# A change to a kernel

A Trainium2 kernel in raw Bass. Each change is traced through the code before it is run; then its result is given, and at the end why.

## The inputs

From the reference program:

~~~python
D_MODEL = 2048
BATCH = 1
SEQ = 256
DEPTH = 2
HG_WIDTH = D_MODEL // 4
MLA_WIDTH = D_MODEL // 2
RW_WIDTH = D_MODEL // 4
MIX_WIDTH = HG_WIDTH + MLA_WIDTH + RW_WIDTH
HG_HEAD_DIM = 128
HG_HEADS = HG_WIDTH // HG_HEAD_DIM
HG_CHUNK = 64
MLA_NOPE = 128
MLA_ROPE = 64
MLA_V = 128
MLA_HEADS = MLA_WIDTH // MLA_V
MLA_Q_RANK = 512
MLA_KV_RANK = 256
MLA_QK_DIM = MLA_NOPE + MLA_ROPE
ROPE_THETA = 10000.0
Q_BLOCK = 128
MASK_VALUE = -1e30
RW_HEAD = 64
RW_HEADS = RW_WIDTH // RW_HEAD
RW_W_RANK = 64
RW_A_RANK = 64
RW_V_RANK = 32
RW_G_RANK = 128
RW_GN_EPS = 64e-5
RW_SIZES = (RW_WIDTH, RW_WIDTH, RW_WIDTH, RW_W_RANK, RW_A_RANK, RW_G_RANK)
RW_IN = sum(RW_SIZES)
IN_SIZES = (HG_WIDTH, HG_WIDTH, HG_WIDTH, HG_WIDTH, MLA_Q_RANK, MLA_KV_RANK, MLA_ROPE, RW_IN)
IN_WIDTH = sum(IN_SIZES)
D_FF = ((8 * D_MODEL + 3 * 256 - 1) // (3 * 256)) * 256
RMS_EPS = 1e-6
kernel_name = "hymba_style_hgrn2_mla_rwkv7_hybrid"
~~~

The reference program's inputs, by name, type and shape:

~~~text
x: float32 [1, 256, 2048]
positions: int32 [1, 256]
attn_norm: float32 [2, 2048]
w_in: float32 [2, 2048, 4672]
hg_lower_bounds: float32 [2, 512]
hg_out_norm: float32 [2, 128]
mla_q_a_norm: float32 [2, 512]
mla_w_qb: float32 [2, 512, 1536]
mla_kv_a_norm: float32 [2, 256]
mla_w_kvb: float32 [2, 256, 2048]
mla_q_norm: float32 [2, 192]
mla_k_norm: float32 [2, 192]
rw_mu: float32 [2, 1792]
rw_w0: float32 [2, 512]
rw_w2: float32 [2, 64, 512]
rw_a0: float32 [2, 512]
rw_a2: float32 [2, 64, 512]
rw_g2: float32 [2, 128, 512]
rw_v0: float32 [1, 512]
rw_v1: float32 [1, 512, 32]
rw_v2: float32 [1, 32, 512]
rw_k_k: float32 [2, 512]
rw_k_a: float32 [2, 512]
rw_r_k: float32 [2, 8, 64]
rw_ln_w: float32 [2, 512]
rw_ln_b: float32 [2, 512]
w_o: float32 [2, 2048, 2048]
ffn_norm: float32 [2, 2048]
w_gate_up: float32 [2, 2048, 11264]
w_down: float32 [2, 5632, 2048]
~~~

## The kernel

This version passes the check below. Parts that the changes do not touch are left out, as marked.

~~~python
from contextlib import ExitStack
import numpy as np
import concourse.bass as bass
from concourse import mybir
F32 = mybir.dt.float32
F32R = mybir.dt.float32r
U32 = mybir.dt.uint32
I32 = mybir.dt.int32
ALU = mybir.AluOpType
ACT = mybir.ActivationFunctionType
AX = mybir.AxisListType
P = 128
D = 2048
SEQ = 256
TT = SEQ // P
DEPTH = 2
KT = D // P
CH = 512
# ... lines 19 to 28 left out
RC = 64
NC = SEQ // RC
JC = 4 * NC
# ... lines 32 to 35 left out
MAGIC = 12582912.0
# ... lines 37 to 39 left out
RAW_SLOTS = 4
# ... lines 41 to 50 left out
CONST_COLS = dict(ident=128, hg_masks=8 * 128, attn=384, reset=1024, ones2=128, idst=64, strict_lo=64,
# ... lines 52 to 54 left out
RW_LEVELS = [2, 4, 8, 16, 32]
def offsets(cols):
    at, out = 0, {}
# ... lines 58 to 62 left out
CON, N_CON = offsets(CONST_COLS)
LOR, N_LOR = offsets(LORA_COLS)
def build(nc, stream, x_in, positions, params, consts, lora, gains, rows, out):
    with ExitStack() as ctx:
        def sb(name, shape, dt=F32, on=ctx):
            return on.enter_context(nc.sbuf_tensor(name, shape, dt))
        def sem(name):
            return ctx.enter_context(nc.semaphore(name))
        x = sb("x", [P, TT, D])
        hT_hi = sb("hT_hi", [P, KT, SEQ], F32R)
        hT_lo = sb("hT_lo", [P, KT, SEQ], F32R)
# ... lines 74 to 76 left out
        con = sb("con", [P, N_CON])
# ... lines 78 to 80 left out
        derived = sb("derived", [P, DEPTH, 12])
        rkb = sb("rkb", [P, 4, P])
        cs = sb("cs", [P, 2, TT, 32])
        small = sb("small", [P, 256])
# ... lines 85 to 91 left out
        ARENA = 22528
        arena = sb("arena", [P, ARENA])
        def at(off, *shape):
            n = int(np.prod(shape))
            assert off + n <= ARENA
            v = arena[:, off:off + n]
            if len(shape) == 2:
                return v.rearrange("p (a b) -> p a b", b=shape[1])
            if len(shape) == 3:
                return v.rearrange("p (a b c) -> p a b c", b=shape[1], c=shape[2])
            return v
        RING_END = 8192
# ... lines 104 to 107 left out
        HG_AT = RING_END + 5248 + 4096
        hg_q = at(0, 4, SEQ)
# ... lines 110 to 116 stand in the diff
        hg_diag = at(HG_AT + 1024, 8, P)
        hg_cross = at(HG_AT + 2048, 4, P)
# ... lines 119 to 134 left out
        rT = at(7168, 4, SEQ)
        rkT = kvaT[:, 0, :]
# ... lines 137 to 171 stand in the diff
        def C(name):
            return con[:, CON[name][0]:CON[name][1]]
        ident = C("ident")
        idst = C("idst")
        hg_masks = C("hg_masks").rearrange("p (l t) -> p l t", t=P)
        lev_lo = C("lev_lo").rearrange("p (l t) -> p l t", t=RC)
        def par_of(l, name):
            return par[:, l, PAR[name][0]:PAR[name][1]]
        def lora_of(name):
            return lor[:, LOR[name][0]:LOR[name][1]]
        def over(v, n, m):
            return v.unsqueeze(1).broadcast_to([P, n, m])
# ... lines 184 to 191 stand in the diff
        half_used = sem("half_used")
        plain_used = sem("plain_slot_used")
        acc_free = [sem("acc_even_free"), sem("acc_odd_free")]
        x_updated = sem("x_updated")
        names = {}
        def S(name):
            if name not in names:
                names[name] = sem(name)
            return names[name]
        block = ctx.enter_context(nc.Block())
        def chunk_ends(s4, j):
# ... lines 203 to 209 stand in the diff
                    if j < N_IN + 4:
                        if l or j >= 4:
                            sp.wait_ge(lo_done, 2 * (s0 + j - 3))
# ... lines 213 to 219 left out
                with sp.Fori(0, N_FFN // 4) as i:
                    for j in range(4):
                        sp.wait_ge(lo_done, i * 8 + 2 * (s0 + N_IN + N_O + j - 3))
                        sp.dma_start(raw[:, j, :],
                                     stream[bass.ds(i * 4 + (g0 + FFN_AT + j), 1), :, :].rearrange(
                                         "o p n -> (o p) n")).then_inc(raw_in[j], 16)
            sp.wait_ge(x_updated, 2 * DEPTH)
            sp.dma_start(out.rearrange("(t p) d -> p t d", p=P), x[:, :, :]).then_inc(out_done, 16)
# ... lines 228 to 235 stand in the diff
                if l:
                    pool.wait_ge(S("hg_gate_ready"), l)
                    pool.wait_ge(S("rw_mix_lo"), l)
                    pool.wait_ge(S("hrow_ready"), 4 * l)
                    pool.dma_start(gain[:, :], gains[2 * l:2 * l + 1, :].broadcast_to([P, D])).then_inc(gain_in, 16)
                pool.dma_start(row[:, :], rows[l:l + 1, :].broadcast_to([P, 128 + 9 * ROPE])).then_inc(row_in, 16)
# ... lines 242 to 247 stand in the diff
                ins.then_inc(s, 1)
                act.wait_ge(s, value)
            def split_hi(g4, s4, j, w=CH):
                act.wait_ge(raw_in[j % 4], g4 * 16 + 16 * (j // 4 + 1))
                for hf in range(2):
                    q = 2 * j + hf
# ... lines 254 to 264 stand in the diff
                nc.scalar.activation(small[:, 4:6], small[:, 2:4], ACT.Sqrt).then_inc(S("x_std"), 1)
                for g in range(8):
# ... lines 267 to 283 stand in the diff
                act.wait_ge(S("hg_turned"), 2 * l + 1)
                nc.scalar.activation(hg_q.rearrange("p h t -> p (h t)"), bank(0, 2), ACT.Silu).then_inc(S("hg_q_ready"), 1)
# ... lines 286 to 291 left out
                for h in range(HG_H):
                    nc.scalar.activation(hg_b[:, h, :], hg_sig[:, h, :], ACT.Ln, bias=derived[:, l, h:h + 1],
                                         scale=derived[:, l, 4 + h:5 + h]).then_inc(S("hg_logf"), 1)
                for k in range(8):
                    act.wait_ge(S("hg_exponent"), 8 * l + k + 1)
# ... lines 297 to 303 stand in the diff
                        nc.scalar.activation(small[:, 160:176].rearrange("p (h c) -> p h c", h=4),
                                             hg_b.rearrange("p h (c i) -> p h c i", i=64)[:, :, :, 63],
                                             ACT.Exp).then_inc(S("hg_total_exp"), 1)
# ... lines 307 to 325 left out
                for k in range(6):
                    dst = qaT[:, k, :] if k < 4 else kvaT[:, k - 4, :]
# ... lines 328 to 381 left out
                if l:
# ... lines 383 to 385 left out
                    for j in range(4):
                        nc.scalar.activation(rw_e[0][:, j, :], bank(6, 2)[:, j * SEQ:(j + 1) * SEQ], ACT.Sigmoid,
# ... lines 388 to 393 stand in the diff
                act.wait_ge(S("rw_exponent"), 3 * l + 2)
# ... lines 395 to 409 stand in the diff
                        S("rw_sa_ready"), 1)
                act.wait_ge(S("rw_y_centred"), ev)
                nc.scalar.activation(ysq, yc, ACT.Square).then_inc(S("rw_y_squares"), 1)
# ... lines 413 to 419 stand in the diff
                    split_hi(g4o, s4o, j)
# ... lines 421 to 423 left out
                for pairs in PAIRS:
# ... lines 425 to 435 left out
                    def turned_hi(i, p0):
                        act.wait_ge(S("act_turned"), i + (p0 + 1))
                        dst = act_hi[:, bass.ds(i * 4, 4), :] if not isinstance(i, int) else act_hi[:, 4 * i:4 * i + 4, :]
# ... lines 439 to 451 left out
        def _(dve):
            steps = [0]
            chain = sem("dve_steps")
            def v(ins):
# ... lines 456 to 461 stand in the diff
            tt, ts, stt = nc.vector.tensor_tensor, nc.vector.tensor_scalar, nc.vector.scalar_tensor_tensor
            red, rec, cp = nc.vector.tensor_reduce, nc.vector.reciprocal, nc.vector.tensor_copy
            ADD, SUB, MUL, MAX = ALU.add, ALU.subtract, ALU.mult, ALU.max
# ... lines 465 to 470 left out
            def norm(n):
# ... lines 472 to 479 left out
                for g in range(8):
# ... lines 481 to 520 stand in the diff
                norm(2 * l)
                def store_p(c):
                    w = IN_CHUNKS[c][1]
                    dst = (p_hg[:, :, c * CH:(c + 1) * CH] if c < 4 else p_mla[:, :, 0:512] if c == 4
# ... lines 525 to 532 left out
                for c in range(len(IN_CHUNKS)):
# ... lines 534 to 539 stand in the diff
                dve.wait_ge(row_in, 16 * ev)
# ... lines 541 to 554 left out
                v(tt(hg_kend.rearrange("p h (c i) -> p (h c) i", i=64),
                     b4[:, :, 63:64].broadcast_to([P, JC, 64]), b4, SUB))
# ... lines 557 to 565 stand in the diff
                    v(tt(e[:, :, 0, :], r, b[:, :, 0, :], SUB))
                    vs(tt(e[:, :, 1, :], b[:, :, 1, :], r, SUB), "hg_exponent", 8 * l + k + 1)
                def factors(k):
                    m = HG_LEVELS[k]
                    dve.wait_ge(S("hg_exp"), 8 * l + k + 1)
                    if k < 2:
                        dst, src = ((hg_kend, hg_k), (hg_qbeg, hg_q))[k]
                        v(tt(dst, dst, src, MUL))
                        if k == 1:
# ... lines 575 to 581 stand in the diff
                    dve.wait_ge(S("hg_level_mm"), 8 * l + k + 1)
                    vs(nc.vector.copy_predicated(hg_diag[:, :, :], over(hg_masks[:, k, :], 8, P).bitcast(U32),
                                                 bank(4 + 2 * (k % 2), 2).rearrange("p (n t) -> p n t", n=8)),
                       "hg_masked", 8 * l + k + 1)
# ... lines 586 to 593 left out
                v(cp(hg_q128[:, :, 0:64], hg_qbeg[:, :, 128:192]))
# ... lines 595 to 606 stand in the diff
                dve.wait_ge(S("hg_std"), ev)
# ... lines 608 to 683 left out
                v(nc.vector.memset(pT[:, :, 0:1], 0.0))
# ... lines 685 to 696 stand in the diff
                    v(tt(rw_e[2], v_first[:, :, :], rw_v, SUB))
                    v(tt(rw_e[2], rw_e[2], rw_e[0], MUL))
# ... lines 699 to 704 stand in the diff
                v(tt(rw_kk, rw_kk, rw_e[1], MUL))
                dve.wait_ge(S("rw_a_ready"), 4 * ev)
# ... lines 707 to 714 left out
                b3 = rw_b.rearrange("p j (c i) -> p (j c) i", i=RC)
                v(ts(small[:, 32:48], b3[:, :, RC - 1], 0.5, None, MUL))
                v(tt(b3, b3, along(small[:, 32:48], RC), SUB))
                dve.sem_inc(S("rw_exponent"), 2)
                dve.wait_ge(S("rw_bonus_mm"), ev)
                v(tt(rw_bonus.rearrange(flat), bank(2, 2), rw_v.rearrange(flat), MUL))
# ... lines 721 to 758 stand in the diff
                    if c < NC - 1:
# ... lines 760 to 778 left out
                v(tt(yc, yc, along(small[:, 80:96], RC), MUL))
# ... lines 780 to 793 stand in the diff
                    xs = x[:, :, c * CH:(c + 1) * CH]
                    tt(xs, xs, psum[:, b0:b0 + 2, :], ADD).then_inc(acc_free[b0 // 2], 1)
# ... lines 796 to 852 left out
        def _(pe):
# ... lines 854 to 857 left out
            def slots(s4, js, k0, n_k, b0, lhi, llo, w=CH):
                for n, j in enumerate(js):
                    for hf in range(2):
# ... lines 861 to 863 left out
                        for k2 in range(2):
                            k = k0 + 4 * n + 2 * hf + k2
                            cols = slice(k2 * w, (k2 + 1) * w)
# ... lines 867 to 882 left out
            def heads(fn):
                last = None
# ... lines 885 to 891 stand in the diff
                acc0 = l * (len(IN_CHUNKS) // 2 + 2 + sum(PAIRS) + 4)
# ... lines 893 to 903 left out
                def level(k):
                    if k >= 2:
                        pe.wait_ge(S("hg_masked"), 8 * l + k - 1)
                    if k == 0:
# ... lines 908 to 914 stand in the diff
                            last = mm(bank(4 + 2 * (k % 2), 2)[:, n * P:(n + 1) * P], left[:, h, d * P:(d + 1) * P],
                                      right[:, h, d * P:(d + 1) * P], start=True, stop=True)
                    last.then_inc(S("hg_level_mm"), 1)
# ... lines 918 to 1029 left out
                pe.wait_ge(S("rw_rk"), ev)
                pe.wait_ge(S("rw_a_ready"), 4 * ev)
# ... lines 1032 to 1081 stand in the diff
                            for hp in (slice(0, 64), slice(64, 128)):
                                for n, (left, right) in enumerate(terms):
# ... lines 1084 to 1105 stand in the diff
                for c in range(NC):
                    for j in range(4):
# ... lines 1108 to 1175 left out
    return np.ascontiguousarray(np.concatenate([np.asarray(out[n], np.float32) for n in CONST_COLS], 1))
# ... lines 1177 to 1215 left out
        params.append(np.concatenate([par[n] for n in PARAM_COLS], 1))
# ... lines 1217 to 1233 left out
~~~

## The check

Each version is built for the chip and then run in the instruction-level simulator with its race detector on. The run must end, and the outputs must be finite and agree with the reference within bounds. A version can fail by a data race, a semaphore race, a deadlock, NaN or inf, wrong values, a read of memory that it has not written, or a refusal by the build. The simulator fills memory that was never written with NaN and refuses most reads of bytes that still belong to an earlier tile. The race detector takes semaphore waits and drains, with what follows from them, as order. Queue order serves between TensorE's matmuls and transposes, except in the row-tile case below; on another engine it does not order a compute instruction's write after an earlier compute instruction's read, whatever the distance. It also counts as data races, when nothing orders them, two engines on one PSUM bank and 32-partition quadrant, reads included; two matmuls from different row tiles of one tiling mode into one bank and quadrant; and two Pool instructions in which different Q7 cores both read or both write the same 16 partitions, the cores being counted from each operand's start partition. A wait on an engine's compute instruction covers its earlier compute instructions. Most reads of SBUF or PSUM bytes last written under another tensor's name are refused, padding included.

## Change 1, to the kernel above

~~~diff
--- before.py
+++ after.py
@@ -110,7 +110,7 @@
         hg_k = at(1024, 4, SEQ)
         hg_sig = at(2048, 4, SEQ)
         hg_b = at(3072, 4, SEQ)
-        hg_e = [at(4096, 4, SEQ), at(5120, 4, SEQ)]
+        hg_e = [at(4096, 4, SEQ), at(5120, 4, SEQ), at(HG_AT + 3584, 4, SEQ)]
         hg_kend = at(6144, 4, SEQ)
         hg_qbeg = at(7168, 4, SEQ)
         hg_gate = at(HG_AT, TT, CH)
@@ -137,35 +137,42 @@
         rb = gain[:, 0:1280].rearrange("p (t n) -> p t n", t=TT)
         rtmp = gain[:, 1280:1280 + 576].rearrange("p (t h n) -> p t h n", t=TT, h=9)
         pT = at(0, RW_F, SEQ + 1)
-        v_st = at(0, JC, RC)
-        b_st = at(1024, JC, RC)
-        k_st = at(2048, JC, RC)
         pm = at(3600, RW_F, SEQ)
         rw_r, rw_k, rw_v = pm[:, 0:4, :], pm[:, 4:8, :], pm[:, 8:12, :]
         rw_sig = at(7184, 256)
-        mab = at(8192, JC, RC)
-        mab_t = at(9216, JC, RC)
-        mak_t = at(10240, JC, RC)
         RB = 11776
         rw_w = at(RB, 4, SEQ)
-        rw_a = at(RB + 1024, 4, SEQ)
-        rw_g = at(RB + 2048, 4, SEQ)
-        rw_kk = at(RB + 3072, 4, SEQ)
-        rw_b = at(RB + 4096, 4, SEQ)
-        rw_e = [at(RB + 5120, 4, SEQ), at(RB + 6144, 4, SEQ), at(RB + 7168, 4, SEQ)]
-        rw_bonus = at(RB + 8192, 4, SEQ)
-        rw_tmp = at(RB + 9216, 4, SEQ)
-        mrb_t = at(RB, JC, RC)
-        inv = at(RB + 4096, JC, RC)
-        inv_t = at(RB + 5120, JC, RC)
-        g_t = at(RB + 6144, JC, RC)
-        b_lev = at(RB + 7168, JC, RC)
-        mrk_t = at(RB + 9216, JC, RC)
-        rhs = at(8192, 4, RC)
-        sa = at(8192 + 256, 4, RC)
-        state = [at(8192 + 512, 4, RC), at(8192 + 768, 4, RC)]
-        yc = at(9216, JC, RC)
-        ysq = at(RB + 6144, JC, RC)
+        rw_tmp = at(RB + 1024, 4, SEQ)
+        rw_a = at(RB + 2048, 4, SEQ)
+        rw_g = at(RB + 3072, 4, SEQ)
+        rw_kk = at(RB + 4096, 4, SEQ)
+        rw_b = at(RB + 5120, 4, SEQ)
+        rw_e = [at(RB + 6144, 4, SEQ), at(RB + 7168, 4, SEQ), at(RB + 8192, 4, SEQ)]
+        rw_bonus = at(RB + 9216, 4, SEQ)
+        ar = at(RB, JC, 2, RC)
+        diag_v = at(0, JC, P)
+        diag_b = at(8192, JC, P)
+        diag_k = at(RB + 5120, JC, P)
+        diag_a = at(RB + 7168, JC, P)
+        v_st = at(2048, JC, RC)
+        k_st = at(3072, JC, RC)
+        b_st = at(10240, JC, RC)
+        mab = at(4096, JC, RC)
+        mab_t = at(5120, JC, RC)
+        mak_t = at(6144, JC, RC)
+        mrk_t = at(7168, JC, RC)
+        mrb_t = at(RB + 4096, JC, RC)
+        inv = at(0, JC, RC)
+        inv_t = at(1024, JC, RC)
+        g_t = mab_t
+        diag_x, diag_g, diag_l = diag_b, diag_k, diag_a
+        rhs = at(RB + 2048, 4, RC)
+        sa = at(RB + 2048 + 256, 4, RC)
+        state = [at(RB + 2048 + 512, 4, RC), at(RB + 2048 + 768, 4, RC)]
+        yc = at(0, JC, RC)
+        ysq = at(RB + 5120, JC, RC)
+        y_out = at(RB + 6144, 4, SEQ)
+        EVEN, ODD = slice(0, 64), slice(64, 128)
         psum = ctx.enter_context(nc.psum_tensor("psum", [P, 8, CH], F32))
         def bank(b, n=1):
             return psum[:, b:b + n, :].rearrange("p a b -> p (a b)")
@@ -184,8 +191,9 @@
         def along(v, m):
             return v.unsqueeze(2).broadcast_to([P, v.shape[1], m])
         raw_in = [sem(f"raw_in{s}") for s in range(RAW_SLOTS)]
-        x_in_sem, con_in, par_in, row_in, lora_in, pos_in = (sem(n) for n in (
-            "x_loaded", "consts_loaded", "params_loaded", "rows_loaded", "lora_loaded", "positions_loaded"))
+        x_in_sem = [sem(f"x_loaded{t}") for t in range(TT)]
+        ident_in, con_in, par_in, row_in, lora_in, pos_in = (sem(n) for n in (
+            "ident_loaded", "consts_loaded", "params_loaded", "rows_loaded", "lora_loaded", "positions_loaded"))
         gain_in = sem("gain_loaded")
         out_done = sem("out_stored")
         hi_done, lo_done = sem("w_hi_written"), sem("w_lo_written")
@@ -203,7 +211,8 @@
             return s4 * 8 + (2 * j + HALF_RING)
         @block.sync
         def _(sp):
-            sp.dma_start(x[:, :, :], x_in.rearrange("(t p) d -> p t d", p=P)).then_inc(x_in_sem, 16)
+            for t in range(TT):
+                sp.dma_start(x[:, t, :], x_in[t * P:(t + 1) * P, :]).then_inc(x_in_sem[t], 16)
             for l in range(DEPTH):
                 g0, s0 = l * SLOTS_PER_LAYER, l * SPLIT_PER_LAYER
                 for j in range(FFN_AT):
@@ -228,8 +237,10 @@
             sp.wait_ge(out_done, 16)
         @block.gpsimd
         def _(pool):
-            pool.dma_start(con[:, :], consts).then_inc(con_in, 16)
             pool.dma_start(gain[:, :], gains[0:1, :].broadcast_to([P, D])).then_inc(gain_in, 16)
+            pool.dma_start(con[:, 0:P], consts[:, 0:P]).then_inc(ident_in, 16)
+            pool.wait_ge(raw_in[RAW_SLOTS - 1], 16)
+            pool.dma_start(con[:, P:N_CON], consts[:, P:N_CON]).then_inc(con_in, 16)
             pool.dma_start(par[:, :, :], params.rearrange("p (l n) -> p l n", l=DEPTH)).then_inc(par_in, 16)
             pool.dma_start(small[:, 200:202].bitcast(I32), positions).then_inc(pos_in, 16)
             for l in range(DEPTH):
@@ -242,6 +253,20 @@
                 pool.dma_start(lor[:, :], lora[l, :, :]).then_inc(lora_in, 16)
                 pool.wait_ge(S("mla_rope_done"), l + 1)
                 pool.dma_start(gain[:, :], gains[2 * l + 1:2 * l + 2, :].broadcast_to([P, D])).then_inc(gain_in, 16)
+                for tile, free in ((diag_b, (("rw_pT_ready", 2),)), (diag_v, (("rw_shifted", 1),)),
+                                   (diag_k, (("rw_exp", 3), ("rw_r_done", 1))), (diag_a, (("rw_ab_done", 1),))):
+                    for name, n in free:
+                        pool.wait_ge(S(name), n * (l + 1))
+                    nc.gpsimd.memset(tile[EVEN, :, 64:128], 0.0).then_inc(S("rw_zeroed"), 1)
+                    nc.gpsimd.memset(tile[ODD, :, 0:64], 0.0).then_inc(S("rw_zeroed"), 1)
+                pool.wait_ge(S("rw_m_ready"), 5 * l + 1)
+                for k in range(len(RW_LEVELS)):
+                    if k:
+                        pool.wait_ge(S("rw_gt_mm"), 10 * l + 2 * k)
+                    for hp in (EVEN, ODD):
+                        nc.gpsimd.tensor_tensor(diag_l[hp, :, hp], mab[hp, :, :],
+                                                lev_lo[hp, k, :].unsqueeze(1).broadcast_to([64, JC, RC]),
+                                                ALU.mult).then_inc(S("rw_level_ready"), 1)
         @block.scalar
         def _(act):
             def chained(ins, s, value):
@@ -254,11 +279,18 @@
                     act.wait_ge(half_used, s4 * 8 + (q + 1))
                     nc.scalar.activation(w_hi[:, q % HALF_RING, 0:2 * w], raw[:, j % 4, hf * 2 * w:(hf + 1) * 2 * w],
                                          ACT.Copy).then_inc(hi_done, 1)
+            def tables():
+                for k in range(2):
+                    act.wait_ge(S("angle_ready"), k + 1)
+                    nc.scalar.activation(cs[:, k, :, :], small[:, 64 * k + 8:64 * k + 72].rearrange(
+                        "p (t n) -> p t n", t=TT), ACT.Sin).then_inc(S("cs_ready"), 1)
+                act.wait_ge(S("lb_shifted"), 1)
+                nc.scalar.activation(small[:, 144:152], small[:, 144:152], ACT.Exp).then_inc(S("lb_exp"), 1)
             def norm(n):
-                act.wait_ge(x_in_sem, 16)
                 if n:
                     act.wait_ge(x_updated, n)
                 for t in range(TT):
+                    act.wait_ge(x_in_sem[t], 16)
                     nc.scalar.activation(hrow[:, t, :], x[:, t, :], ACT.Square,
                                          accum_out=small[:, t:t + 1]).then_inc(S("x_squares"), 1)
                 act.wait_ge(S("x_var"), n + 1)
@@ -267,17 +299,13 @@
                     act.wait_ge(S("norm_turned"), 8 * n + g + 1)
                     nc.scalar.activation(hT_hi[:, 2 * g:2 * g + 2, :], bank(g).rearrange("p (k t) -> p k t", k=2),
                                          ACT.Copy).then_inc(S("hT_hi_ready"), 1)
-            for k in range(2):
-                act.wait_ge(S("angle_ready"), k + 1)
-                nc.scalar.activation(cs[:, k, :, :], small[:, 64 * k + 8:64 * k + 72].rearrange(
-                    "p (t n) -> p t n", t=TT), ACT.Sin).then_inc(S("cs_ready"), 1)
-            act.wait_ge(S("lb_shifted"), 1)
-            nc.scalar.activation(small[:, 144:152], small[:, 144:152], ACT.Exp).then_inc(S("lb_exp"), 1)
             for l in range(DEPTH):
                 ev = l + 1
                 g4, s4 = l * SLOTS_PER_LAYER // 4, l * SPLIT_PER_LAYER // 4
                 norm(2 * l)
                 for j in range(N_IN):
+                    if l == 0 and j == 8:
+                        tables()
                     split_hi(g4, s4, j, IN_CHUNKS[j // 4][1])
                 act.wait_ge(S("p_ready"), len(IN_CHUNKS) * ev)
                 nc.scalar.activation(hg_gate[:, :, :], p_hg[:, :, 1536:2048], ACT.Silu).then_inc(S("hg_gate_silu"), 1)
@@ -297,7 +325,7 @@
                     if k < 2:
                         dst = (hg_kend, hg_qbeg)[k]
                     else:
-                        dst = hg_e[k % 2]
+                        dst = hg_e[k % 3]
                     src = hg_b if k == 1 else dst
                     nc.scalar.activation(dst, src, ACT.Exp).then_inc(S("hg_exp"), 1)
                     if k == 0:
@@ -388,6 +416,10 @@
                                              bias=par_of(l, "v0")[:, j:j + 1]).then_inc(S("rw_vmix_ready"), 1)
                 act.wait_ge(S("rw_kk_mm"), ev)
                 nc.scalar.activation(rw_e[1].rearrange("p j t -> p (j t)"), bank(0, 2), ACT.Sqrt).then_inc(S("rw_kk_norm"), 1)
+                v3, b3, x3 = (z.rearrange("p j (c i) -> p (j c) i", i=RC) for z in (rw_v, rw_a, rw_a))
+                act.wait_ge(S("rw_v_ready"), ev)
+                for hp in (EVEN, ODD):
+                    nc.scalar.activation(diag_v[hp, :, hp], v3[hp, :, :], ACT.Copy).then_inc(S("rw_diag_act"), 1)
                 act.wait_ge(S("rw_exponent"), 3 * l + 1)
                 nc.scalar.activation(rw_e[0], rw_b, ACT.Exp, scale=-C0).then_inc(S("rw_exp"), 1)
                 nc.scalar.activation(rw_e[1], rw_b, ACT.Exp, scale=C0).then_inc(S("rw_exp"), 1)
@@ -395,15 +427,33 @@
                 nc.scalar.activation(small[:, 48:64], small[:, 32:48], ACT.Exp, scale=-C0).then_inc(S("rw_half_decay"), 1)
                 act.wait_ge(S("rw_exponent"), 3 * l + 3)
                 nc.scalar.activation(rw_e[2], rw_e[2], ACT.Exp, scale=-C0).then_inc(S("rw_exp"), 1)
+                act.wait_ge(S("rw_b_done"), ev)
+                nc.scalar.activation(diag_b[EVEN, :, EVEN], b3[EVEN, :, :], ACT.Copy).then_inc(S("rw_diag_act"), 1)
+                act.wait_ge(S("rw_ab_done"), ev)
+                nc.scalar.activation(diag_a[EVEN, :, EVEN], ar[EVEN, :, 0, :], ACT.Copy).then_inc(S("rw_diag_act"), 1)
                 for k, dst in enumerate((v_st, b_st, k_st)):
                     act.wait_ge(S("rw_stack_mm"), 3 * l + k + 1)
                     nc.scalar.activation(dst.rearrange("p a b -> p (a b)"), bank(2 * k, 2), ACT.Copy).then_inc(
                         S("rw_stacked"), 1)
+                def spread_x(n):
+                    act.wait_ge(S("rw_x"), 10 * l + n + 1)
+                    h8 = slice(8 * (n % 2), 8 * (n % 2) + 8)
+                    nc.scalar.activation(diag_x[EVEN, h8, EVEN], inv[EVEN, h8, :], ACT.Copy).then_inc(S("rw_diag_x_act"), 1)
+                spread_x(0)
+                spread_x(1)
                 for k in range(len(RW_LEVELS)):
+                    last = k == len(RW_LEVELS) - 1
                     for hf in range(2):
+                        h8 = slice(8 * hf, 8 * hf + 8)
                         act.wait_ge(S("rw_gt_mm"), 10 * l + 2 * k + hf + 1)
-                        nc.scalar.activation(g_t[:, 8 * hf:8 * hf + 8, :].rearrange("p a b -> p (a b)"), bank(hf),
+                        nc.scalar.activation(g_t[:, h8, :].rearrange("p a b -> p (a b)"), bank(hf),
                                              ACT.Copy).then_inc(S("rw_gt_ready"), 1)
+                        if not last:
+                            nc.scalar.activation(diag_g[EVEN, h8, EVEN], bank(hf)[EVEN, :].rearrange(
+                                "p (n t) -> p n t", n=8), ACT.Copy).then_inc(S("rw_diag_g_act"), 1)
+                    if not last:
+                        spread_x(2 * k + 2)
+                        spread_x(2 * k + 3)
                 for c in range(NC):
                     act.wait_ge(S("rw_sa_mm"), NC * l + c + 1)
                     nc.scalar.activation(sa.rearrange("p a b -> p (a b)"), bank(1)[:, 0:256], ACT.Copy).then_inc(
@@ -413,7 +463,7 @@
                 act.wait_ge(S("rw_y_var"), ev)
                 nc.scalar.activation(small[:, 112:128], small[:, 96:112], ACT.Sqrt).then_inc(S("rw_y_std"), 1)
                 act.wait_ge(S("rw_out"), ev)
-                nc.scalar.activation(hT_hi[:, 12:16, :], rw_e[1], ACT.Copy).then_inc(S("rw_mix_hi"), 1)
+                nc.scalar.activation(hT_hi[:, 12:16, :], y_out, ACT.Copy).then_inc(S("rw_mix_hi"), 1)
                 act.wait_ge(S("rw_mix_lo"), ev)
                 s4o, g4o = s4 + N_IN // 4, g4 + (N_IN + N_PLAIN) // 4
                 for j in range(N_O):
@@ -456,6 +506,11 @@
                 steps[0] += 1
                 ins.then_inc(chain, 1)
                 dve.wait_ge(chain, steps[0])
+            def u(ins):
+                steps[0] += 1
+                ins.then_inc(chain, 1)
+            def settle():
+                dve.wait_ge(chain, steps[0])
             def vs(ins, name, value):
                 ins.then_inc(S(name), 1)
                 dve.wait_ge(S(name), value)
@@ -481,40 +536,41 @@
                     dve.wait_ge(S("hT_hi_ready"), 8 * n + g + 1)
                     tt(hT_lo[:, 2 * g:2 * g + 2, :], bank(g).rearrange("p (k t) -> p k t", k=2),
                        hT_hi[:, 2 * g:2 * g + 2, :].bitcast(F32), SUB).then_inc(S("hT_ready"), 1)
-            dve.wait_ge(pos_in, 16)
-            dve.wait_ge(con_in, 16)
-            v(cp(small[:, 202:204], small[:, 200:202].bitcast(I32)))
-            ang = small[:, 72:136].rearrange("p (t n) -> p t n", t=TT)
-            co = small[:, 8:72]
-            turns = arena[:, RING_END + 4096:RING_END + 4096 + 64]
-            for t in range(TT):
-                v(ts(ang[:, t, :], C("inv_freq"), small[:, 202 + t:203 + t], None, MUL))
-            ang = small[:, 72:136]
-            v(ts(turns, ang, 1.0 / (2 * np.pi), MAGIC, MUL, ADD))
-            v(ts(turns, turns, MAGIC, None, SUB))
-            for part in (6.28125, 0.0019340515136718750, 1.2556659146e-06):
-                v(stt(ang, turns, -part, ang, MUL, ADD))
-            v(ts(ang, ang, 3.1415925, -3.1415925, ALU.min, MAX))
-            v(stt(co, ang, -1.0, ang, MUL, MAX))
-            vs(ts(co, co, -1.0, float(np.pi / 2), MUL, ADD), "angle_ready", 1)
-            dve.sem_inc(S("angle_ready"), 1)
-            dve.wait_ge(par_in, 16)
-            lb0, lb1 = par_of(0, "hg_lb"), par_of(1, "hg_lb")
-            v(tt(small[:, 136:140], lb0, lb1, MAX))
-            v(tt(small[:, 144:148], lb0, small[:, 136:140], SUB))
-            vs(tt(small[:, 148:152], lb1, small[:, 136:140], SUB), "lb_shifted", 1)
-            dve.wait_ge(S("lb_exp"), 1)
-            v(tt(small[:, 136:140], small[:, 144:148], small[:, 148:152], ADD))
-            v(rec(small[:, 140:144], small[:, 136:140]))
-            v(tt(small[:, 144:148], small[:, 144:148], small[:, 140:144], MUL))
-            v(tt(small[:, 148:152], small[:, 148:152], small[:, 140:144], MUL))
-            v(tt(derived[:, 0, 0:4], small[:, 144:148], small[:, 144:148], SUB))
-            v(tt(derived[:, 1, 0:4], small[:, 144:148], small[:, 148:152], ADD))
-            v(tt(derived[:, 1, 0:4], derived[:, 1, 0:4], small[:, 144:148], SUB))
-            for l in range(DEPTH):
-                v(ts(derived[:, l, 4:8], derived[:, l, 0:4], -1.0, 1.0, MUL, ADD))
-                v(ts(derived[:, l, 8:12], par_of(l, "k_a"), -1.0, 1.0, MUL, ADD))
-            dve.sem_inc(S("derived_ready"), 1)
+            def tables():
+                dve.wait_ge(pos_in, 16)
+                dve.wait_ge(con_in, 16)
+                v(cp(small[:, 202:204], small[:, 200:202].bitcast(I32)))
+                ang = small[:, 72:136].rearrange("p (t n) -> p t n", t=TT)
+                co = small[:, 8:72]
+                turns = arena[:, HG_AT:HG_AT + 64]
+                for t in range(TT):
+                    v(ts(ang[:, t, :], C("inv_freq"), small[:, 202 + t:203 + t], None, MUL))
+                ang = small[:, 72:136]
+                v(ts(turns, ang, 1.0 / (2 * np.pi), MAGIC, MUL, ADD))
+                v(ts(turns, turns, MAGIC, None, SUB))
+                for part in (6.28125, 0.0019340515136718750, 1.2556659146e-06):
+                    v(stt(ang, turns, -part, ang, MUL, ADD))
+                v(ts(ang, ang, 3.1415925, -3.1415925, ALU.min, MAX))
+                v(stt(co, ang, -1.0, ang, MUL, MAX))
+                vs(ts(co, co, -1.0, float(np.pi / 2), MUL, ADD), "angle_ready", 1)
+                dve.sem_inc(S("angle_ready"), 1)
+                dve.wait_ge(par_in, 16)
+                lb0, lb1 = par_of(0, "hg_lb"), par_of(1, "hg_lb")
+                v(tt(small[:, 136:140], lb0, lb1, MAX))
+                v(tt(small[:, 144:148], lb0, small[:, 136:140], SUB))
+                vs(tt(small[:, 148:152], lb1, small[:, 136:140], SUB), "lb_shifted", 1)
+                dve.wait_ge(S("lb_exp"), 1)
+                v(tt(small[:, 136:140], small[:, 144:148], small[:, 148:152], ADD))
+                v(rec(small[:, 140:144], small[:, 136:140]))
+                v(tt(small[:, 144:148], small[:, 144:148], small[:, 140:144], MUL))
+                v(tt(small[:, 148:152], small[:, 148:152], small[:, 140:144], MUL))
+                v(tt(derived[:, 0, 0:4], small[:, 144:148], small[:, 144:148], SUB))
+                v(tt(derived[:, 1, 0:4], small[:, 144:148], small[:, 148:152], ADD))
+                v(tt(derived[:, 1, 0:4], derived[:, 1, 0:4], small[:, 144:148], SUB))
+                for l in range(DEPTH):
+                    v(ts(derived[:, l, 4:8], derived[:, l, 0:4], -1.0, 1.0, MUL, ADD))
+                    v(ts(derived[:, l, 8:12], par_of(l, "k_a"), -1.0, 1.0, MUL, ADD))
+                dve.sem_inc(S("derived_ready"), 1)
             for l in range(DEPTH):
                 ev = l + 1
                 s4 = l * SPLIT_PER_LAYER // 4
@@ -534,6 +590,8 @@
                     for j in range(4):
                         if j == 2 and c:
                             store_p(c - 1)
+                        if l == 0 and c == 2 and j == 0:
+                            tables()
                         split_lo(s4, 4 * c + j, IN_CHUNKS[c][1])
                 store_p(len(IN_CHUNKS) - 1)
                 flat = "p h t -> p (h t)"
@@ -557,9 +615,9 @@
                 dve.sem_inc(S("hg_exponent"), 2)
                 def exponent(k):
                     m = HG_LEVELS[k]
-                    if k >= 4:
-                        dve.wait_ge(S("hg_level_mm"), 8 * l + k - 1)
-                    e = hg_e[k % 2].rearrange("p h (n two m) -> p (h n) two m", two=2, m=m)
+                    if k >= 5:
+                        dve.wait_ge(S("hg_level_mm"), 8 * l + k - 2)
+                    e = hg_e[k % 3].rearrange("p h (n two m) -> p (h n) two m", two=2, m=m)
                     b = hg_b.rearrange("p h (n two m) -> p (h n) two m", two=2, m=m)
                     n = 1024 // (2 * m)
                     r = b[:, :, 0, m - 1:m].broadcast_to([P, n, m])
@@ -575,7 +633,7 @@
                             dve.sem_inc(S("hg_factors"), 1)
                         return
                     e, kk, qq = (z.rearrange("p h (n two m) -> p (h n) two m", two=2, m=m)
-                                 for z in (hg_e[k % 2], hg_k, hg_q))
+                                 for z in (hg_e[k % 3], hg_k, hg_q))
                     v(tt(e[:, :, 0, :], e[:, :, 0, :], kk[:, :, 0, :], MUL))
                     vs(tt(e[:, :, 1, :], e[:, :, 1, :], qq[:, :, 1, :], MUL), "hg_factors", 7 * l + k)
                 def masked(k):
@@ -595,12 +653,12 @@
                 v(tt(hg_q128[:, :, 64:128], hg_qbeg[:, :, 192:256], tot[:, :, 2:3].broadcast_to([P, 4, 64]), MUL))
                 dve.sem_inc(S("hg_cross_factors"), 1)
                 masked(0)
-                masked(1)
                 for k in range(2, 8):
                     factors(k)
-                    if 2 <= k - 1 and k + 1 < 8 and k + 1 >= 4:
-                        exponent(k + 1)
-                    masked(k)
+                    if k + 2 < 8:
+                        exponent(k + 2)
+                    masked(k - 1)
+                masked(7)
                 dve.wait_ge(S("hg_squares"), ev)
                 v(red(small[:, 176:184], hg_sq.rearrange("p h (d n) -> p (h d) n", n=P), AX.X, ADD))
                 vs(ts(small[:, 184:192], small[:, 176:184], 1.0 / P, EPS, MUL, ADD), "hg_var", ev)
@@ -685,12 +743,14 @@
                 dve.wait_ge(S("rw_pT_ready"), 2 * ev)
                 v(tt(pm, pT[:, :, 0:SEQ], pT[:, :, 1:SEQ + 1], SUB))
                 for f in range(RW_F):
-                    v(stt(pm[:, f, :], pm[:, f, :], par_of(l, "mu")[:, f:f + 1], pT[:, f, 1:SEQ + 1], MUL, ADD))
+                    u(stt(pm[:, f, :], pm[:, f, :], par_of(l, "mu")[:, f:f + 1], pT[:, f, 1:SEQ + 1], MUL, ADD))
+                settle()
                 dve.sem_inc(S("rw_shifted"), 1)
                 v(tt(rw_kk, rw_k, along(par_of(l, "k_k"), SEQ), MUL))
                 v(tt(rw_b, rw_kk, rw_kk, MUL))
                 for j in range(4):
-                    v(ts(rkb[:, j, :], C("ones2"), par_of(l, "r_k")[:, j:j + 1], None, MUL))
+                    u(ts(rkb[:, j, :], C("ones2"), par_of(l, "r_k")[:, j:j + 1], None, MUL))
+                settle()
                 dve.sem_inc(S("rw_kk_squares"), 1)
                 if l:
                     dve.wait_ge(S("rw_vmix_ready"), 4 * l)
@@ -699,6 +759,7 @@
                     v(tt(rw_v, rw_v, rw_e[2], ADD))
                 else:
                     v(cp(v_first[:, :, :], rw_v))
+                dve.sem_inc(S("rw_v_ready"), 1)
                 dve.wait_ge(S("rw_kk_norm"), ev)
                 v(ts(rw_e[1], rw_e[1], 1e-12, None, MAX))
                 v(rec(rw_e[1], rw_e[1]))
@@ -721,38 +782,57 @@
                 v(tt(rw_e[2], rw_b, rw_w, SUB))
                 dve.sem_inc(S("rw_exponent"), 1)
                 dve.wait_ge(S("rw_exp"), 3 * l + 1)
-                v(tt(rw_r, rw_r, rw_e[0], MUL))
+                r3, k3r, kk3, b3r, e0, e1, e2 = (z.rearrange("p j (c i) -> p (j c) i", i=RC) for z in (
+                    rw_r, rw_k, rw_kk, rw_a, rw_e[0], rw_e[1], rw_e[2]))
+                vs(tt(ar[:, :, 1, :], r3, e0, MUL), "rw_r_done", ev)
                 dve.wait_ge(S("rw_exp"), 3 * l + 2)
-                v(tt(rw_a, rw_a, rw_e[1], MUL))
-                v(tt(rw_k, rw_k, rw_e[1], MUL))
+                vs(tt(rw_a, rw_a, rw_e[1], MUL), "rw_b_done", ev)
+                cp(diag_b[ODD, :, ODD], b3r[ODD, :, :]).then_inc(S("rw_diag_dve"), 1)
                 dve.wait_ge(S("rw_exp"), 3 * l + 3)
-                v(tt(rw_kk, rw_kk, rw_e[2], MUL))
-                dve.sem_inc(S("rw_factors"), 1)
+                for hp in (EVEN, ODD):
+                    tt(diag_k[hp, :, hp], k3r[hp, :, :], e1[hp, :, :], MUL).then_inc(S("rw_diag_dve"), 1)
+                dve.wait_ge(S("rw_diag_dve"), 4 * l + 3)
+                vs(tt(ar[:, :, 0, :], kk3, e2, MUL), "rw_ab_done", ev)
+                cp(diag_a[ODD, :, ODD], ar[ODD, :, 0, :]).then_inc(S("rw_diag_dve"), 1)
                 dve.wait_ge(S("rw_half_decay"), ev)
                 hd = small[:, 48:64].rearrange("p (j c) -> p j c", j=4)
                 md = small[:, 64:80].rearrange("p (j c) -> p j c", j=4)
                 v(tt(md[:, :, 0:3], hd[:, :, 0:3], hd[:, :, 1:4], MUL))
-                for k, (dst, mask) in enumerate(((mab, "strict_lo"), (mab_t, "strict_up"), (mak_t, "strict_up"),
-                                                 (mrb_t, "incl_up"), (mrk_t, "incl_up"))):
-                    b0 = (0, 2, 4, 6, 0)[k]
-                    dve.wait_ge(S("rw_m_mm"), 5 * l + k + 1)
-                    vs(tt(dst, bank(b0, 2).rearrange("p (n t) -> p n t", n=JC), over(C(mask), JC, RC), MUL),
-                       "rw_m_ready", 5 * l + k + 1)
-                v(tt(inv, mab, over(C("pair_lo"), JC, RC), MUL))
-                v(stt(inv, inv, -1.0, over(idst, JC, RC), MUL, ADD))
-                v(tt(inv_t, mab_t, over(C("pair_up"), JC, RC), MUL))
-                v(stt(inv_t, inv_t, -1.0, over(idst, JC, RC), MUL, ADD))
+                left4, right4 = (bank(b0, 4).rearrange("p (n two t) -> p n two t", n=JC, two=2) for b0 in (0, 4))
+                for k, (dst, src, mask, product) in enumerate((
+                        (mab, bank(6, 2).rearrange("p (n t) -> p n t", n=JC), "strict_lo", 1),
+                        (mab_t, left4[:, :, 0, :], "strict_up", 2), (mrb_t, left4[:, :, 1, :], "incl_up", 2),
+                        (mak_t, right4[:, :, 0, :], "strict_up", 3), (mrk_t, right4[:, :, 1, :], "incl_up", 3))):
+                    dve.wait_ge(S("rw_m_mm"), 3 * l + product)
+                    vs(tt(dst, src, over(C(mask), JC, RC), MUL), "rw_m_ready", 5 * l + k + 1)
+                    if k == 2:
+                        v(tt(inv, mab, over(C("pair_lo"), JC, RC), MUL))
+                        v(stt(inv, inv, -1.0, over(idst, JC, RC), MUL, ADD))
+                        dve.sem_inc(S("rw_x"), 2)
+                        v(tt(inv_t, mab_t, over(C("pair_up"), JC, RC), MUL))
+                        v(stt(inv_t, inv_t, -1.0, over(idst, JC, RC), MUL, ADD))
+                        dve.sem_inc(S("rw_xt"), 2)
+                        for hf in range(2):
+                            h8 = slice(8 * hf, 8 * hf + 8)
+                            cp(diag_x[ODD, h8, ODD], inv[ODD, h8, :]).then_inc(S("rw_diag_x_dve"), 1)
                 for k in range(len(RW_LEVELS)):
-                    v(tt(b_lev, mab, over(lev_lo[:, k, :], JC, RC), MUL))
-                    dve.sem_inc(S("rw_level_ready"), 1)
                     last = k == len(RW_LEVELS) - 1
+                    for hf in range(2):
+                        if not last:
+                            h8 = slice(8 * hf, 8 * hf + 8)
+                            dve.wait_ge(S("rw_gt_mm"), 10 * l + 2 * k + hf + 1)
+                            cp(diag_g[ODD, h8, ODD], bank(hf)[ODD, :].rearrange("p (n t) -> p n t", n=8)).then_inc(
+                                S("rw_diag_g_dve"), 1)
                     for hf in range(2):
                         h8 = slice(8 * hf, 8 * hf + 8)
                         dve.wait_ge(S("rw_dinv_mm"), 10 * l + 2 * k + hf + 1)
                         if not last:
-                            v(tt(inv[:, h8, :], inv[:, h8, :], bank(2 + hf).rearrange("p (n t) -> p n t", n=8), SUB))
-                        v(tt(inv_t[:, h8, :], inv_t[:, h8, :], bank(4 + hf).rearrange("p (n t) -> p n t", n=8), SUB))
-                    dve.sem_inc(S("rw_inv_ready"), 1)
+                            vs(tt(inv[:, h8, :], inv[:, h8, :], bank(2 + hf).rearrange("p (n t) -> p n t", n=8), SUB),
+                               "rw_x", 10 * l + 2 * k + hf + 3)
+                            cp(diag_x[ODD, h8, ODD], inv[ODD, h8, :]).then_inc(S("rw_diag_x_dve"), 1)
+                        tt(inv_t[:, h8, :], inv_t[:, h8, :], bank(4 + hf).rearrange("p (n t) -> p n t", n=8), SUB).then_inc(
+                            S("rw_xt"), 1)
+                dve.wait_ge(S("rw_xt"), 12 * ev)
                 for c in range(NC):
                     dve.wait_ge(S("rw_rhs_mm"), NC * l + c + 1)
                     vs(ts(rhs.rearrange("p a b -> p (a b)"), bank(0)[:, 0:256], -1.0, None, MUL), "rw_rhs_ready", NC * l + c + 1)
@@ -780,14 +860,15 @@
                 dve.sem_inc(S("rw_y_normed"), 1)
                 dve.wait_ge(S("rw_y_turned"), ev)
                 for j in range(4):
-                    v(ts(rw_e[1][:, j, :], bank(0, 2)[:, j * SEQ:(j + 1) * SEQ], par_of(l, "ln_w")[:, j:j + 1],
+                    u(ts(y_out[:, j, :], bank(0, 2)[:, j * SEQ:(j + 1) * SEQ], par_of(l, "ln_w")[:, j:j + 1],
                          par_of(l, "ln_b")[:, j:j + 1], MUL, ADD))
-                v(tt(rw_e[1], rw_e[1], rw_bonus, ADD))
+                settle()
+                v(tt(y_out, y_out, rw_bonus, ADD))
                 dve.wait_ge(S("rw_g_ready"), ev)
-                v(tt(rw_e[1], rw_e[1], rw_g, MUL))
+                v(tt(y_out, y_out, rw_g, MUL))
                 dve.sem_inc(S("rw_out"), 1)
                 dve.wait_ge(S("rw_mix_hi"), ev)
-                vs(tt(hT_lo[:, 12:16, :], rw_e[1], hT_hi[:, 12:16, :].bitcast(F32), SUB), "rw_mix_lo", ev)
+                vs(tt(hT_lo[:, 12:16, :], y_out, hT_hi[:, 12:16, :].bitcast(F32), SUB), "rw_mix_lo", ev)
                 s4o = s4 + N_IN // 4
                 def add_x(s, j, c, b0):
                     dve.wait_ge(half_used, chunk_ends(s, j))
@@ -885,7 +966,7 @@
                 for p0 in (0, 64):
                     last = fn(slice(p0, p0 + 64))
                 return last
-            pe.wait_ge(con_in, 16)
+            pe.wait_ge(ident_in, 16)
             for l in range(DEPTH):
                 ev = l + 1
                 s4 = l * SPLIT_PER_LAYER // 4
@@ -908,7 +989,7 @@
                         pe.wait_ge(S("hg_qk_ready"), ev)
                     else:
                         pe.wait_ge(S("hg_factors"), 7 * l + k)
-                    left, right = ((hg_k, hg_q) if k == 0 else (hg_kend, hg_qbeg) if k == 1 else (hg_e[k % 2],) * 2)
+                    left, right = ((hg_k, hg_q) if k == 0 else (hg_kend, hg_qbeg) if k == 1 else (hg_e[k % 3],) * 2)
                     for h in range(HG_H):
                         for d in range(TT):
                             n = h * TT + d
@@ -1032,50 +1113,56 @@
                 for j in range(4):
                     last = mm(bank(2, 2)[:, j * SEQ:(j + 1) * SEQ], rkb[:, j, :], rw_e[2][:, j, :], start=True, stop=True)
                 last.then_inc(S("rw_bonus_mm"), 1)
-                def pairwise(b0, left, right):
+                def both_heads(b0, ns, left, right, w):
                     last = None
-                    for n in range(JC):
-                        j, c = n // NC, n % NC
-                        cols = slice(c * RC, (c + 1) * RC)
-                        last = heads(lambda hp: mm(bank(b0, 2)[hp, n * RC:(n + 1) * RC], left[hp, j, cols], right[hp, j, cols],
-                                                   start=True, stop=True))
+                    for m, n in enumerate(ns):
+                        last = mm(bank(b0, 8 - b0)[:, m * w:(m + 1) * w], left[:, n, :], right(n), start=True, stop=True)
                     return last
-                pe.wait_ge(S("rw_factors"), ev)
+                def b_of(n):
+                    return rw_a[:, n // NC, (n % NC) * RC:(n % NC + 1) * RC]
+                def ar_of(n):
+                    return ar[:, n, :, :].rearrange("p two i -> p (two i)")
+                pe.wait_ge(S("rw_zeroed"), 8 * l + 4)
+                pe.wait_ge(S("rw_diag_act"), 4 * l + 2)
+                both_heads(0, range(JC), diag_v, lambda n: idst, RC).then_inc(S("rw_stack_mm"), 1)
+                pe.wait_ge(S("rw_diag_act"), 4 * l + 3)
+                pe.wait_ge(S("rw_diag_dve"), 4 * l + 1)
+                pe.wait_ge(S("rw_a_ready"), 4 * ev)
+                both_heads(2, range(JC), diag_b, lambda n: idst, RC).then_inc(S("rw_stack_mm"), 1)
+                pe.wait_ge(S("rw_zeroed"), 8 * l + 6)
+                pe.wait_ge(S("rw_diag_dve"), 4 * l + 3)
                 pe.wait_ge(S("rw_g_ready"), ev)
-                for k, src in enumerate((rw_v, rw_a, rw_k)):
-                    for n in range(JC):
-                        j, c = n // NC, n % NC
-                        last = heads(lambda hp: mm(bank(2 * k, 2)[hp, n * RC:(n + 1) * RC], src[hp, j, c * RC:(c + 1) * RC],
-                                                   idst[hp, :], start=True, stop=True))
-                    last.then_inc(S("rw_stack_mm"), 1)
-                for k, (b0, left, right) in enumerate(((0, rw_kk, rw_a), (2, rw_a, rw_kk), (4, rw_k, rw_kk), (6, rw_a, rw_r),
-                                                       (0, rw_k, rw_r))):
-                    if k < 3:
-                        pe.wait_ge(S("rw_stacked"), 3 * l + k + 1)
-                    if k == 4:
-                        pe.wait_ge(S("rw_m_ready"), 5 * l + 1)
-                    pairwise(b0, left, right).then_inc(S("rw_m_mm"), 1)
-                def products(b0, left, right, hf):
-                    last = None
-                    for n in range(8 * hf, 8 * hf + 8):
-                        last = heads(lambda hp: mm(bank(b0 + hf)[hp, (n % 8) * RC:(n % 8 + 1) * RC], left[hp, n, :],
-                                                   right[hp, n, :], start=True, stop=True))
-                    return last
-                pe.wait_ge(S("rw_m_ready"), 5 * ev)
+                both_heads(4, range(JC), diag_k, lambda n: idst, RC).then_inc(S("rw_stack_mm"), 1)
+                pe.wait_ge(S("rw_zeroed"), 8 * ev)
+                pe.wait_ge(S("rw_diag_act"), 4 * ev)
+                pe.wait_ge(S("rw_diag_dve"), 4 * ev)
+                both_heads(6, range(JC), diag_a, b_of, RC).then_inc(S("rw_m_mm"), 1)
+                pe.wait_ge(S("rw_stacked"), 3 * l + 2)
+                both_heads(0, range(JC), diag_b, ar_of, 2 * RC).then_inc(S("rw_m_mm"), 1)
+                pe.wait_ge(S("rw_stacked"), 3 * ev)
+                pe.wait_ge(S("rw_m_ready"), 5 * l + 1)
+                both_heads(4, range(JC), diag_k, ar_of, 2 * RC).then_inc(S("rw_m_mm"), 1)
                 for k in range(len(RW_LEVELS)):
-                    pe.wait_ge(S("rw_level_ready"), 5 * l + k + 1)
-                    if k:
-                        pe.wait_ge(S("rw_inv_ready"), 5 * l + k)
+                    last = k == len(RW_LEVELS) - 1
+                    pe.wait_ge(S("rw_level_ready"), 10 * l + 2 * k + 2)
                     for hf in range(2):
-                        products(0, b_lev, inv_t, hf).then_inc(S("rw_gt_mm"), 1)
+                        ns = range(8 * hf, 8 * hf + 8)
+                        pe.wait_ge(S("rw_xt"), 12 * l + 2 * k + hf + 1)
+                        both_heads(hf, ns, diag_l, lambda n: inv_t[:, n, :], RC).then_inc(S("rw_gt_mm"), 1)
+                    if k == 0:
+                        pe.wait_ge(S("rw_m_ready"), 5 * ev)
                     for hf in range(2):
+                        ns = range(8 * hf, 8 * hf + 8)
                         pe.wait_ge(S("rw_gt_ready"), 10 * l + 2 * k + hf + 1)
-                        if k < len(RW_LEVELS) - 1:
-                            products(2, g_t, inv, hf)
-                        products(4, inv, g_t, hf).then_inc(S("rw_dinv_mm"), 1)
-                pe.wait_ge(S("rw_inv_ready"), 5 * ev)
+                        if not last:
+                            pe.wait_ge(S("rw_diag_g_act"), 8 * l + 2 * k + hf + 1)
+                            pe.wait_ge(S("rw_diag_g_dve"), 8 * l + 2 * k + hf + 1)
+                            both_heads(2 + hf, ns, diag_g, lambda n: inv[:, n, :], RC)
+                        pe.wait_ge(S("rw_diag_x_act"), 10 * l + 2 * k + hf + 1)
+                        pe.wait_ge(S("rw_diag_x_dve"), 10 * l + 2 * k + hf + 1)
+                        both_heads(4 + hf, ns, diag_x, lambda n: g_t[:, n, :], RC).then_inc(S("rw_dinv_mm"), 1)
+                pe.wait_ge(S("rw_xt"), 12 * ev)
                 for c in range(NC):
-                    cols = slice(c * RC, (c + 1) * RC)
                     def each(b0, off, terms):
                         last = None
                         for j in range(4):
@@ -1084,22 +1171,22 @@
                                     last = mm(bank(b0, 2)[hp, off + j * RC:off + (j + 1) * RC], left(hp, j), right(hp, j),
                                               start=(n == 0), stop=(n == len(terms) - 1))
                         return last
-                    def feat(z):
-                        return lambda hp, j: z[hp, j, cols]
+                    def in_ar(which):
+                        return lambda hp, j: ar[hp, NC * j + c, which, :]
                     def stacked(z):
                         return lambda hp, j: z[hp, NC * j + c, :]
                     def pair_of(z):
                         return lambda hp, j: z[hp, j, :]
                     if c:
                         pe.wait_ge(S("rw_state_ready"), 3 * l + c)
-                    carried = [(feat(rw_kk), pair_of(state[c % 2]))] if c else []
+                    carried = [(in_ar(0), pair_of(state[c % 2]))] if c else []
                     each(0, 0, carried + [(stacked(mak_t), stacked(v_st))]).then_inc(S("rw_rhs_mm"), 1)
                     pe.wait_ge(S("rw_rhs_ready"), NC * l + c + 1)
                     each(1, 0, [(stacked(inv_t), pair_of(rhs))]).then_inc(S("rw_sa_mm"), 1)
                     pe.wait_ge(S("rw_sa_ready"), NC * l + c + 1)
                     if c < NC - 1:
                         each(2, 0, [(stacked(b_st), pair_of(sa)), (stacked(k_st), stacked(v_st))]).then_inc(S("rw_state_mm"), 1)
-                    carried = [(feat(rw_r), pair_of(state[c % 2]))] if c else []
+                    carried = [(in_ar(1), pair_of(state[c % 2]))] if c else []
                     last = each(6, 256 * c, carried + [(stacked(mrb_t), pair_of(sa)), (stacked(mrk_t), stacked(v_st))])
                 last.then_inc(S("rw_y_mm"), 1)
                 pe.wait_ge(S("rw_y_normed"), ev)
~~~

### Trace

1. Hunks in order.
- `hg_e` gains a third buffer at `HG_AT + 3584`.
- RWKV arena re-laid: `ar`, `diag_v/b/k/a`, aliases `g_t = mab_t`, `diag_x, diag_g, diag_l`, `y_out`.
- `x_in_sem` per tile; new `ident_in`; split x load.
- Pool: `con` loaded in two DMAs; memsets (`rw_zeroed`); `diag_l` products (`rw_level_ready`).
- ScalarE: `tables()` moved to j == 8; `hg_e[k % 3]`; copies into `diag_v/b/a/x/g`, one reading `bank(hf)[EVEN]`.
- VectorE: `u`/`settle`; `tables()` moved to c == 2; exponent look-ahead of 2; new factor, mask and inverse code.
- TensorE: `ident_in`; `both_heads` matmuls, banks 0 to 7.

2. Loads. `ident` is the first key of `CONST_COLS`, 128 wide, so `con[:, 0:P]` holds it. Pool's `wait_ge(raw_in[3], 16)` is met by SP's slot 3 load at l=0, j=3, which has no wait (`if l or j >= 4`). TensorE's later reads of `idst` follow VectorE semaphores behind `dve.wait_ge(con_in, 16)`. Each x DMA has its own semaphore, waited on before the Square.

3. `tables()`. Can the move deadlock? VectorE calls it before `split_lo` of slot 8, ScalarE before `split_hi` of slot 8. VectorE needs `lb_exp`; ScalarE gives it after `angle_ready` 2 and `lb_shifted` 1, both raised earlier in VectorE's call. ScalarE must first finish slots 0 to 7, whose waits on `half_used` reach only earlier slots. No cycle in the printed lines. `turns` is at HG_AT = 8192+5248+4096 = 17536, inside `hg_gate`; ScalarE writes that after `p_ready`, which VectorE raises later. The bodies of `split_lo` and `norm` on VectorE are left out.

4. `hg_e`. The third buffer spans 21120 to 22144, under ARENA 22528, past `hg_cross` (19584 to 20096). Lines 119 to 134 are left out, so a neighbour there cannot be tested. The old loop condition produced exponent(4) to (7), so 2 and 3 come from the left-out lines. New loop: k=2 gives exponent(4) into `hg_e[1]`, free; k=3 gives exponent(5) into `hg_e[2]`, last read by level 2, wait `hg_level_mm` ≥ 8l+3, which is level 2 done; k=5 gives exponent(7) into `hg_e[1]`, wait 8l+5, level 4 done. Level k waits `hg_masked` ≥ 8l+k−1, masked(k−2), issued in trip k−1. `masked` runs 0, 1..6, 7: eight counts.

5. Semaphore counts per layer. `rw_zeroed` 8 (b, v, k, a: 2, 4, 6, 8); TensorE waits 8l+4, 8l+6, 8·ev, matching. `rw_diag_act` 2+1+1 = 4. `rw_diag_dve` 1+2+1 = 4. `rw_x` 2+8 = 10. `rw_xt` 2+10 = 12. `rw_diag_x_act` and `rw_diag_x_dve` 2+8 = 10. `rw_diag_g_*` 8. `rw_level_ready` 10. `rw_m_mm` 3, `rw_m_ready` 5. Every multiplier agrees.

6. Memsets against earlier users. `diag_k` is RB+5120 to RB+7168: `rw_b` and `rw_e[0]`. Pool waits `rw_exp` ≥ 3·ev (ScalarE's reads of `rw_b`; the third Exp follows `rw_exponent` 3l+3, raised after VectorE's `tt(rw_e[2], rw_b, rw_w, SUB)`) and `rw_r_done` (read of e0). `diag_a` covers `rw_e[1]`, `rw_e[2]`; `rw_ab_done` follows both reads, and the bonus matmul's read of `rw_e[2]` is behind `dve.wait_ge(S("rw_bonus_mm"), ev)`. `diag_v` covers `pT`, released by `rw_shifted` after `settle()`. The memsets touch EVEN 64:128 and ODD 0:64; the copies touch the diagonal blocks, so the bytes are disjoint. All names are views of `arena`.

7. Pool pair rule. The stated rule counts cores from each operand's start partition. Same-hp instructions map the same core to the same partitions; EVEN and ODD instructions touch different partitions. `diag_l` is rewritten after `rw_gt_mm` ≥ 10l+2k, level k−1's reads; at k=0 `rw_m_ready` 5l+1 follows `rw_m_mm` 3l+1, the read of `diag_a`. Operands are SBUF only, as GpSimd requires.

8. Banks before the level loop. Stacks go to banks 0-1, 2-3, 4-5, mab to 6-7. The `diag_b` product (16×128 columns, banks 0-3) waits `rw_stacked` 3l+2; the `diag_k` product (banks 4-7) waits 3·ev and `rw_m_ready` 5l+1. Each output is 64 or 128 columns inside one bank. Level 0 writes bank 0 after `rw_xt` 12l+1, raised at mask k == 2 after the reads of `left4`. Those are ordered.

9. Readers of `bank(hf)` in the level loop, l=0, k=0, hf=0. ScalarE: `act.wait_ge(S("rw_gt_mm"), 1)`, then `activation(g_t[:, h8, :]..., bank(hf), ACT.Copy)`, reading bank 0 on all 128 partitions, quadrants 0 to 3. VectorE: `dve.wait_ge(S("rw_gt_mm"), 1)`, then `cp(diag_g[ODD, h8, ODD], bank(hf)[ODD, :]...)`, reading bank 0, partitions 64 to 127, quadrants 2 and 3. ScalarE's second copy reads only EVEN, which stays clear of VectorE's quadrants; the `g_t` copy does not.

10. Does anything order the `g_t` copy and the `cp`? VectorE's waits before the `cp` are `rw_m_mm` 1 to 3, its own chain, and `rw_gt_mm`. `rw_m_mm` 3 comes from a matmul issued before the gt matmul, so it carries only ScalarE work up to `rw_stacked`. VectorE has no wait on `rw_gt_ready`; only TensorE waits on it. ScalarE's waits are `rw_x` 1, 2 and `rw_gt_mm`, all raised before the `cp`; it has no wait on `rw_diag_g_dve`. The two reads are unordered. The Trainium skill, page "PSUM — Partial Sum Buffer", states that two engines on one bank and quadrant collide, a ScalarE read against a VectorE read included, and the check counts this as a data race. It recurs for hf=1 and for k=0 to 3 in both layers; only k=4 skips the `cp`.

11. Further suspicions at the same point. `g_t` is `mab_t`: VectorE's read for `inv_t` precedes `rw_xt`, hence gt, hence the copy; closed. `diag_g` is `diag_k`: the writes at k=0 wait `rw_gt_mm`, on a matmul after the `diag_k` product, and a wait covers earlier instructions of that engine. `diag_x` is `diag_b`: `spread_x(0)` follows `rw_x`, behind `rw_m_mm` 3l+2. `inv` over `diag_v` follows the same wait. `inv[:, h8]` is updated after `rw_dinv_mm`, behind both `rw_diag_x` waits.

12. Tail. `rhs`, `sa`, `state` overlay `rw_a`, last read by the mab matmul and the `diag_b` copies, all before `rw_rhs_mm`. `yc` overlays `inv`; its writer is left out. `y_out` and `ysq` overlay `diag_g`, last read at k=3, before `rw_y_centred`.

13. Weighing. Counts agree and no printed wait forms a cycle. The overlap possibilities in steps 3, 4 and 12 rest on unprinted lines and are set aside. The fault of steps 9 and 10 depends on no schedule: no semaphore links ScalarE's full-bank read to VectorE's ODD read of bank 0. The run should stop with a PSUM bank conflict at layer 0, RWKV level 0, first half.

Verdict before the run: it fails with a data race (chance of passing: 4 in 100).

### Result

The version failed with a data race.

~~~text
PsumBankConflict: PSUM bank conflict (core 0): Activation READ(psum) and the earlier DVE READ(psum) both use PSUM bank 0, partitions 64-95, and nothing orders them: the earlier instruction is DVE instruction #286 and engine Activation is only synchronized with DVE instructions through #281.
Prior Instruction I-3265 : DVE TensorCopy wait:S[rw_gt_mm]>=1 out=[dt.float32@arena_set+1458752:[[22528, 64], [128, 8], [1, 64]]] in=[dt.float32@psum_set+262144:[[4096, 64], [1, 512]]]  update:S[rw_diag_g_dve]++1
Current Instruction I-859 : ACT Activation wait:S[rw_gt_mm]>=1 out=[dt.float32@arena_set+5120:[[22528, 128], [1, 512]]] in=[dt.float32@psum_set:[[4096, 128], [1, 512]], 0, 1, 0] func=ActivationFunctionType.Copy  update:S[rw_gt_ready]++1
~~~

## Trying a fix

Steps 9 and 10 found this fault: I-859 is ScalarE's `g_t` copy of `bank(0)`, I-3265 is VectorE's `cp` into `diag_g`, DVE #286; ScalarE is ordered only through #281. The repair must make VectorE wait on `rw_gt_ready`, which the `g_t` copy already raises.

~~~diff
--- before.py
+++ after.py
@@ -821,5 +821,5 @@
                         if not last:
                             h8 = slice(8 * hf, 8 * hf + 8)
-                            dve.wait_ge(S("rw_gt_mm"), 10 * l + 2 * k + hf + 1)
+                            dve.wait_ge(S("rw_gt_ready"), 10 * l + 2 * k + hf + 1)
                             cp(diag_g[ODD, h8, ODD], bank(hf)[ODD, :].rearrange("p (n t) -> p n t", n=8)).then_inc(
                                 S("rw_diag_g_dve"), 1)
~~~

The `cp` now follows the `g_t` copy of its half in all four levels, and through it the matmul. ScalarE's remaining `EVEN` read keeps to other quadrants. `rw_gt_ready` rises ten times a layer, so the count fits. Both `g_t` copies of a level need only `rw_gt_mm`, which does not wait for the `cp`s, so no cycle appears. What remains is a second fault in the later RWKV steps or the unprinted tail. Chance of passing: 85 in 100.

The patched version passed the check.

The run confirms that the changed wait closes the conflict in the check; the patched version was not run on a chip. It cures the fault; each `cp` now also follows what ScalarE issued before that `g_t` copy, such as the EVEN copy of the first half. "must make VectorE wait" is too strong: ScalarE's copy could instead wait on `rw_diag_g_dve`. "does not wait for the `cp`s" holds within one level; later levels wait through `rw_xt`.

## Why change 1 failed

The rule is in the check's statement: two engines on one PSUM bank and quadrant need an order, reads included. Before the change, VectorE's level loop read only `bank(2 + hf)` and `bank(4 + hf)`, so ScalarE was the sole reader of `bank(hf)` there.

A run on a chip could go wrong (none was made): one increment releases both reads, and the Trainium skill, "PSUM — Partial Sum Buffer", reports status 1004 and wrong read data for overlapping reads.

The trace in hindsight. Steps 9 and 10 decided it, and both hold. Step 4's "issued in trip k−1" is false for level 2: `masked(0)` stands before the loop, whose first trip is k=2; the order it needs is there all the same. Step 6 leaves out `diag_b`, whose memsets wait on `rw_pT_ready`; the earlier users of its bytes are not all printed.

Steps 3, 4 and 12 leaned on left-out lines: the body of VectorE's `split_lo`, neighbours of the third `hg_e` buffer, the source of exponent(2) and (3), and the writer of `yc`. The patched version keeps all of these unchanged and passed, which settles them for the simulator's check only. Step 10's recurrence at hf=1 and k=1 to 3 follows from the code but was not run unpatched, since that run stopped at the first conflict. The trace named no second fault, and the patched run showed none.

To carry over. When a change adds a second engine to the evacuation of a PSUM bank, list every access to that bank by partition range, including older full-width copies, and require an order, by waits or drains directly or through another engine, between any two accesses of different engines that share a 32-partition quadrant. A common wait on the producing matmul does not order the readers against each other.
